# A change to a kernel

A Trainium2 kernel in raw Bass. Each change is traced through the code before it is run; then its result is given, and at the end why.

## The inputs

From the reference program:

~~~python
D_MODEL = 1024
BATCH = 1
SEQ = 512
DEPTH = 2
N_A = DEPTH // 2
N_B = DEPTH - N_A
N_HEADS = 16
HEAD_DIM = D_MODEL // N_HEADS
CONV_W = 31
FFN_DIM = 2816
FFN_CONV_W = 3
PLE_DIM = 256
Q_BLOCK = 128
LN_EPS = 1e-5
DN_ALPHA = (2.0 * DEPTH) ** 0.25
DN_BETA = (8.0 * DEPTH) ** -0.25
D_MIX = D_MODEL
GLA_HEADS = 4
GLA_DK = 64
GLA_DV = 128
GLA_WIDTH = GLA_HEADS * GLA_DV
GLA_KEY_WIDTH = GLA_HEADS * GLA_DK
GLA_GATE_RANK = 16
GLA_GATE_TEMP = 16.0
GLA_CHUNK = 64
MLA_HEADS = 4
MLA_NOPE = 128
MLA_ROPE = 64
MLA_QK = MLA_NOPE + MLA_ROPE
MLA_DV = 128
MLA_WIDTH = MLA_HEADS * MLA_DV
MLA_Q_RANK = 256
MLA_KV_RANK = 128
ROPE_THETA = 10000.0
EPS = 1e-6
IN_SPLITS = (GLA_KEY_WIDTH, GLA_KEY_WIDTH, GLA_WIDTH, GLA_GATE_RANK, GLA_WIDTH,
             MLA_Q_RANK, MLA_KV_RANK, MLA_ROPE, MLA_WIDTH)
D_IN = sum(IN_SPLITS)
_drawn_inputs = setup_inputs
def setup_inputs(seed=0):
    out = dict(first_inputs(seed))
    for name, value in second_inputs(seed + 1).items():
        if name != "x":
            out[name + "_2"] = value
    return out
def setup_inputs(seed=0):
    import zlib
    import numpy as np
    out = dict(_drawn_inputs(seed))
    spreads = {}
    factors = {'a_pw1_b': 4.223,
     'a_dw_b': 3.973,
     'a_ln_g': 7.214,
     'a_ln_b': 8.0,
     'ffn_conv_b': 6.864,
     'b_gla_gate_2': 8.0,
     'gla_norm_g_2': 4.676,
     'mla_q_norm_g_2': 8.0,
     'mla_kv_norm_g_2': 8.0,
     'q_head_g_2': 8.0,
     'k_head_g_2': 8.0}
    for name, (base, spread) in spreads.items():
        noise = np.random.default_rng([zlib.crc32(name.encode()), seed]).standard_normal(out[name].shape)
        drawn = base * np.exp(spread * noise) if base else spread * noise
        out[name] = __import__('jax').numpy.asarray(drawn.astype(out[name].dtype))
    for name, factor in factors.items():
        out[name] = (out[name] * factor).astype(out[name].dtype)
    return out
~~~

## The kernel

This version passes the check below. Parts that the changes do not touch are left out, as marked.

~~~python
from contextlib import ExitStack
import concourse.bass as bass
from concourse import mybir
ALU = mybir.AluOpType
ACT = mybir.ActivationFunctionType
AX = mybir.AxisListType
F32 = mybir.dt.float32
FR = mybir.dt.float32r
BF = mybir.dt.bfloat16
I32 = mybir.dt.int32
S = 512
D = 1024
KD = 8
# ... lines 14 to 16 left out
ALPHA = 4.0 ** 0.25
# ... lines 18 to 21 left out
LNEXP = 6
def grouped(mat, nk, cols, g):
    out = []
    for c0 in range(0, len(cols), g):
        out += [(mat, k, c) for k in range(nk) for c in cols[c0:c0 + g]]
    return out
# ... lines 28 to 32 left out
def weight_order():
    o = []
    def align():
        while len(o) % 4:
            o.append(None)
    for f in range(8):
        o.extend([("pw1", k, f) for k in range(KD)] + [("pw1", k, 8 + f) for k in range(KD)])
    o += grouped("pw2", KD, list(range(8)), 4)
    for layer in range(2):
        if layer == 1:
            o += grouped("wq", KD, list(range(8)), 4)
            o += grouped("wk", KD, list(range(8)), 4)
# ... lines 45 to 47 left out
            o += grouped("wo", KD, list(range(8)), 1)
        for f0 in range(0, 8, 4):
            o += grouped(f"pg{layer}", KD, list(range(f0, f0 + 4)), 4)
            o += grouped(f"pp{layer}", 2, list(range(f0, f0 + 4)), 1)
        o += ffn_order(layer)
        o += grouped(f"down{layer}", FT, list(range(8)), 1)
# ... lines 54 to 68 stand in the diff
def param_order():
    o = [("b1", 16), ("dww", 8 * TAPS), ("dwb", 8), ("lng", 8), ("lnb", 8), ("b2", 8)]
    for i in range(2):
        o += [(f"mixg{i}", 8), (f"mixb{i}", 8), (f"fcw{i}", 3 * FT), (f"fcb{i}", FT),
              (f"fg{i}", 8), (f"fb{i}", 8), (f"ng{i}", 8), (f"bgg{i}", 2), (f"glag{i}", 1),
              (f"mqg{i}", 2), (f"mkvg{i}", 1), (f"qgn{i}", 1), (f"qga{i}", 1), (f"qgb{i}", 1),
              (f"kgn{i}", 1), (f"kga{i}", 1), (f"kgb{i}", 1)]
    at, n = {}, 0
    for name, w in o:
        at[name] = n
        n += w
# ... lines 80 to 87 stand in the diff
        self.count = {}
    def put(self, eng, fn, *deps, inc=True, sem=None, by=1):
        sem = sem or eng
        tok = None
        if inc:
            self.count[sem] = self.count.get(sem, 0) + by
            tok = (sem, self.count[sem])
        self.items[eng].append((fn, flat(deps), sem if inc else None, by))
        return tok
    def last(self):
        return [(e, self.count[e]) for e in ("pe", "act", "dve", "pool") if e in self.count]
    def emit(self, eng, e, sems):
        seen = {}
        for fn, deps, sem, by in self.items[eng]:
            for s, v in deps:
                if seen.get(s, 0) < v:
# ... lines 104 to 122 left out
    def __init__(self, t, free=()):
        self.t = t
        self.free = list(free)
def build(nc, a, out):
# ... lines 127 to 131 left out
    def sb(stack, name, shape, dt=F32):
        return stack.enter_context(nc.sbuf_tensor(name, shape, dt))
    with ctx:
        bank = [Buf(ctx.enter_context(nc.psum_tensor(f"bank{i}", [128, 512], F32))) for i in range(8)]
        cst = sb(ctx, "cst", [128, NCONST])
        prm = sb(ctx, "prm", [128, npar])
        identb = sb(ctx, "identb", [128, 128], BF)
        msb = sb(ctx, "msb", [128, 128], BF)
        mml = sb(ctx, "mml", [128, 128], BF)
        acc_s = Buf(sb(ctx, "acc_s", [128, S]))
        acc_q = Buf(sb(ctx, "acc_q", [128, S]))
        X = sb(ctx, "X", [128, KD, S])
        XH = sb(ctx, "XH", [128, KD, S], FR)
        XL = sb(ctx, "XL", [128, KD, S], FR)
# ... lines 146 to 149 left out
        def C(name, rows=slice(0, 128)):
            o, n = CONST[name]
            return cst[rows, o:o + n]
        def P(name, j=0, rows=slice(0, 128)):
            return prm[rows, par[name] + j:par[name] + j + 1]
        def act(o, i, f, *deps, bias=None, scale=None, accum=None):
            kw = {}
            if bias is not None:
                kw["bias"] = bias
            if scale is not None:
                kw["scale"] = scale
            if accum is not None:
                kw["accum_out"] = accum
            return q.put("act", lambda e: e.activation(o, i, f, **kw), *deps)
        def stt(o, i0, s, i1, op0, op1, *deps):
            return q.put("dve", lambda e: e.scalar_tensor_tensor(out=o, in0=i0, scalar=s, in1=i1,
                                                                  op0=op0, op1=op1), *deps)
        def tt(o, i0, i1, op, *deps, eng="dve"):
            return q.put(eng, lambda e: e.tensor_tensor(o, i0, i1, op), *deps)
        def ts(o, i0, s1, s2, op0, op1, *deps, eng="dve"):
            if op1 is None:
                return q.put(eng, lambda e: e.tensor_scalar(o, i0, s1, None, op0), *deps)
            return q.put(eng, lambda e: e.tensor_scalar(o, i0, s1, s2, op0, op1), *deps)
        def cp(o, i, *deps, eng="dve"):
            return q.put(eng, lambda e: e.tensor_copy(o, i), *deps)
        def table(n):
            q.put("act", lambda e: e.add_instruction(mybir.InstLoadActFuncSet(
                name=nc.get_next_instruction_name(), engine=mybir.EngineType.Activation, act_func_set_id=n)), inc=False)
        def mm(o, l, r, start, stop, *deps, inc=False):
            return q.put("pe", lambda e: e.matmul(o, l, r, start=start, stop=stop, skip_group_check=True),
                         *deps, inc=inc)
        def dma(sem, o, i, *deps, eng="sp"):
            return q.put(eng, lambda e: e.dma_start(o, i), *deps, sem=sem, by=16)
        def split(h, l, x, *deps, hi="act"):
            if hi == "act":
                t = act(h, x, ACT.Copy, *deps)
            else:
                t = cp(h, x, *deps)
            return tt(l, x, h.bitcast(F32), ALU.subtract, t, *deps)
        t_c = dma("d_c", cst[:, :], a["consts"])
# ... lines 190 to 196 left out
        def make_unit(u):
            r, h, l = wraw[u % RAW], wh[u % SLOTS], wl[u % SLOTS]
            t1 = act(h.t[:, :], r.t[:, :], ACT.Copy, ready[("raw", u)], h.free)
            t2 = tt(l[:, :], r.t[:, :], h.t[:, :].bitcast(F32), ALU.subtract, t1, ready[("raw", u)], h.free)
# ... lines 201 to 210 left out
        def take(what, n=1):
            while order[state["pos"]] is None:
                skip()
            p = state["pos"]
# ... lines 215 to 219 left out
            state["pos"] += n
            s = u % SLOTS
            ends = state["pos"] % NU == 0
            return (wh[s].t[:, j * 128:(j + n) * 128], wl[s][:, j * 128:(j + n) * 128], ready[u], ends, wh[s])
        def skip():
            p = state["pos"]
            if p % NU == 0:
                ensure(p // NU)
# ... lines 228 to 233 stand in the diff
                xh, xl, dep = rhs(k)
                for c, b in zip(cols, banks):
                    h, l, wd, ends, slot = take((mat, k, c))
                    o = b.t[:, 0:n]
                    last = k == nk - 1
                    mm(o, h, xh, k == 0, False, wd, dep, b.free if k == 0 else None)
                    mm(o, h, xl, False, False)
                    t = mm(o, l, xh, False, last, inc=last or ends)
                    if ends:
# ... lines 243 to 248 stand in the diff
            got = [bank[(nb[0] + i) % pool] for i in range(n)]
            nb[0] += n
            return got
        def linear(mat, nk, cols, g, rhs, evac, pool=6):
            for c0 in range(0, len(cols), g):
                cc = cols[c0:c0 + g]
                bb = banks(len(cc), pool)
                for c, b, t in zip(cc, bb, group(mat, nk, cc, bb, rhs)):
                    b.free = [evac(c, b.t, t)]
        def token_major(mat, nk, c0, bb, lhs):
            toks = []
            for k in range(nk):
                h, l, wd, ends, slot = take((mat, k, c0), 4)
                xh, xl, dep = lhs(k)
                for i, b in enumerate(bb):
                    ts_ = slice(i * 128, (i + 1) * 128)
                    last = k == nk - 1
                    mm(b.t[:, :], xh[:, ts_], h, k == 0, False, wd, dep, b.free if k == 0 else None)
                    mm(b.t[:, :], xl[:, ts_], h, False, False)
                    t = mm(b.t[:, :], xh[:, ts_], l, False, last, inc=last or (ends and i == 3))
                    if last:
# ... lines 270 to 275 stand in the diff
                self.b = [Buf(sb(stack, f"{name}{i}", shape, dt), free) for i in range(n)]
                self.n = 0
            def get(self):
                self.n += 1
                return self.b[(self.n - 1) % len(self.b)]
        tmp = Ring(ctx, "tmp", 4, [128, S])
        sqr = Ring(ctx, "sqr", 2, [128, S])
        t_idb = act(identb[:, :], C("ident"), ACT.Copy, t_c)
        act(msb[:, :], C("msb"), ACT.Copy, t_c)
        act(mml[:, :], C("mml"), ACT.Copy, t_c)
        t_cb = [("act", q.count["act"])]
        class Stats:
            def __init__(self, centred=True, eng="dve"):
                self.c, self.eng, self.n = centred, eng, 0
                self.b = bank[6]
            def add(self, x, dep):
                if self.n == 0:
                    self.x0, self.d0 = x, dep
                    self.tq = act(acc_q.t[:, :], x, ACT.Square, dep, acc_q.free)
# ... lines 295 to 304 left out
            def rows(self):
# ... lines 306 to 311 left out
            def done(self, n, eps):
                m, v, r, nm = st[:, 0:4], st[:, 4:8], st[:, 8:12], st[:, 12:16]
# ... lines 314 to 322 left out
                tr = q.put("pool", lambda e: e.tensor_tensor(r, v, C("mhalf")[:, 0:4], ALU.pow), t1, t_c)
                da = tmp.get()
                idb = C("ident").unsqueeze(1).broadcast_to([128, 4, 128])
                t2 = tt(da.t[:, :].rearrange("p (j n) -> p j n", j=4), idb,
# ... lines 327 to 330 left out
                if self.c:
                    t3 = stt(nm, m, -1.0, r, ALU.mult, ALU.mult, tr)
                    db = tmp.get()
                    t4 = tt(db.t[:, :].rearrange("p (j n) -> p j n", j=4), idb,
# ... lines 335 to 339 left out
        def normalise(sx, src, dst, dh, dl, g, b, func=ACT.Identity, free=()):
# ... lines 341 to 353 left out
        xh = lambda f: XH[:, f, :]
        xl = lambda f: XL[:, f, :]
        ph = ExitStack()
# ... lines 357 to 533 left out
        s3, over = ffn(0, xt, q.last())
        xt = normalise(s3, xa, xa, xh, xl, "fg0", "fb0")
        ph = ExitStack()
        Q = sb(ph, "Q", [128, KD, S])
        K = sb(ph, "K", [128, KD, S])
        pair = {n: Ring(ph, n, 2, [128, S], FR, over) for n in ("qh", "ql", "kh", "kl")}
# ... lines 540 to 631 left out
        def sb_out(h, am, te):
            hp, r = h // 2, slice(64 * (h % 2), 64 * (h % 2) + 64)
            ob = bank[6 + hp % 2]
# ... lines 635 to 652 left out
        cur = sb_scores(0)
        so = sb_soft(0, *cur)
        prev = None
        for h in range(16):
            if h < 15:
                nxt = sb_scores(h + 1)
            if prev:
                to.append(sb_out(h - 1, *prev))
            zt = sb_sum(cur[0], so)
            if h < 15:
                so = sb_soft(h + 1, *nxt)
            prev = sb_exp(h, cur[0], zt)
            cur = nxt
        to.append(sb_out(15, *prev))
        to = to[1::2]
        s4 = Stats()
        def evac_wo(c, b, t):
            t = stt(xa(c), xa(c), ALPHA, b[:, :], ALU.mult, ALU.add, t)
            s4.add(xa(c), t)
            return t
        linear("wo", KD, list(range(8)), 1, lambda k: (xh(k), xl(k), to[k]), evac_wo)
        s4.done(D, 1e-5)
        over = q.last()
        ph.close()
        xt = normalise(s4, xa, xa, xh, xl, "mixg1", "mixb1", free=over)
        s5, over = ffn(1, xt, over)
        xt = normalise(s5, xa, xa, xh, xl, "fg1", "fb1")
# ... lines 680 to 708 stand in the diff
        gk = sb(ph, "gk", [128, 2, S])
        gv = sb(ph, "gv", [128, 4, S])
        gates = sb(ph, "gates", [128, 8, S])
        lab = sb(ph, "lab", [128, 2, S])
        eb = sb(ph, "eb", [128, 2, S])
        PT = sb(ph, "PT", [128, 4, S])
        ket = PT[:, 0:2, :].rearrange("p a (b n) -> p (a b) n", b=2)
        atm = [PT[:, 2 + i, :] for i in range(2)]
        stt_ = sb(ph, "states", [128, 2, 8, 128])
        cq = sb(ph, "cq", [128, 2, S])
        ckv = sb(ph, "ckv", [128, S])
        kpa = sb(ph, "kpa", [128, S])
# ... lines 721 to 745 stand in the diff
            s = Stats(centred=False)
            for f in range(KD):
                s.add(xa(f), xt[f])
            tprev = ("pe", q.count["pe"])
            s.done(D, 1e-6)
            ht = []
            for f in range(KD):
                u = tmp.get()
                t = stt(u.t[:, :], xa(f), P("ng" + L, f), bank[6].t[:, :], ALU.mult, ALU.mult, s.ta, u.free)
                t1 = split(xh(f), xl(f), u.t[:, :], t, tprev, xt[f])
                u.free = [t1]
                ht.append(t1)
            bank[6].free = [t]
            rh = lambda k: (xh(k), xl(k), ht[k])
            fl = over if layer == 0 else q.last()
            atf = [[q.put("dve", lambda e, i=i: e.memset(atm[i], 0.0), fl)] for i in range(2)]
            lrb = tmp.get()
            lr = lrb.t
            got = {}
            def to_sbuf(dst):
                def evac(c, b, t):
                    t = act(dst(c), b[:, :], ACT.Copy, t, fl)
                    got[c] = t
                    return t
                return evac
            def evac0(c, b, t):
                if c == 0:
                    act(kpa[0:64, :], b[0:64, :], ACT.Copy, t, fl)
                    t1 = act(kpa[64:128, :], b[0:64, :], ACT.Copy, t, fl)
                    t2 = cp(lr[64:80, :], b[64:80, :], t, t1, lrb.free)
                    for r0, r1 in ((0, 32), (32, 0), (64, 32), (96, 0)):
                        t2 = cp(kpb[r0:r0 + 32, :], b[r1:r1 + 32, :], t, t1, fl)
                    got[c] = [t1, t2]
                    return t2
# ... lines 780 to 796 stand in the diff
                u, v = tmp.get(), tmp.get()
                t = ts(u.t[:, :], b.t[:, :], P("bgg" + L, i), None, ALU.add, None, t, u.free)
                b.free = [t]
                t = stt(v.t[:, :], u.t[:, :], -1.0, u.t[:, :], ALU.mult, ALU.min, t, v.free)
                t = act(v.t[:, :], v.t[:, :], ACT.Exp, t)
                t = act(v.t[:, :], v.t[:, :], ACT.Ln, t, bias=1.0)
                t = stt(u.t[:, :], u.t[:, :], 0.0, v.t[:, :], ALU.min, ALU.subtract, t)
                v.free = [t]
                t = q.put("dve", lambda e, i=i, u=u: e.tensor_tensor_scan(
                    lab[:, i, :], C("scan"), u.t[:, :], 0.0, ALU.mult, ALU.add), t, fl)
# ... lines 807 to 813 stand in the diff
                t = act(u.t[:, :], lab[:, i, :], ACT.Exp, tb[i], u.free, scale=-0.0625)
                lc = lab[:, i, :].rearrange("p (c n) -> p c n", c=8)
                bl = lc[:, :, 63:64].broadcast_to([128, 8, 64])
                t2 = tt(v.t[:, :].rearrange("p (c n) -> p c n", c=8), bl, lc, ALU.subtract, tb[i], v.free)
                t2 = act(v.t[:, :], v.t[:, :], ACT.Exp, t2, scale=0.0625)
# ... lines 819 to 824 stand in the diff
                    t3 = q.put("pe", lambda e, o=o, x=x: e.transpose(o, x, C("ident")), t2, b.free, inc=j == 3)
                v.free = [t3]
# ... lines 827 to 861 stand in the diff
                for p in range(4):
                    c = slice(p * 128, (p + 1) * 128)
                    t = mm(b.t[:, c], gk[r, i, c], gq[r, i, c], True, True, tki[i], tqd[i],
                           b.free if p == 0 else None, inc=p == 3)
                ta_ = []
                for p in range(4):
                    c = slice(p * 128, (p + 1) * 128)
# ... lines 869 to 884 stand in the diff
                rs.free = [t]
# ... lines 886 to 910 stand in the diff
                t = act(kraw[c], b[:, :], ACT.Copy, t, tla)
# ... lines 912 to 924 stand in the diff
                t2 = stt(v.t[:, :], xb_, gb, sinT[:, :], ALU.mult, ALU.mult, deps, v.free)
                t3 = tt(dst, u.t[:, :], v.t[:, :], ALU.add, t1, t2, free)
                u.free = [t3]
                v.free = [t3]
# ... lines 929 to 985 stand in the diff
                xn[c] = t
# ... lines 987 to 993 stand in the diff
        sems = {n: ctx.enter_context(nc.semaphore("s_" + n)) for n in names}
        block = ctx.enter_context(nc.Block())
        @block.sync
        def _(e):
            q.emit("sp", e, sems)
            e.wait_ge(sems["d_o"], q.count["d_o"])
        @block.tensor
        def _(e):
            q.emit("pe", e, sems)
        @block.scalar
        def _(e):
            q.emit("act", e, sems)
        @block.vector
        def _(e):
            q.emit("dve", e, sems)
        @block.gpsimd
        def _(e):
            q.emit("pool", e, sems)
def lay_out(x):
# ... lines 1013 to 1016 left out
    for i in range(2):
# ... lines 1018 to 1024 left out
        gq, gk, gv, lr, gg, cq, ck, kp, mg = (w[:, a:b] for a, b in zip(edges, edges[1:]))
# ... lines 1026 to 1038 left out
    at, npar = param_order()
    pr = np.zeros((128, npar), np.float32)
    def put(name, v):
        v = v.reshape(-1, 128).T
        pr[:, at[name]:at[name] + v.shape[1]] = v
# ... lines 1044 to 1068 left out
    return {"wstream": ws, "params": pr, "xt": turn(f["x"][0], KD),
            "pt": np.stack([turn(f["p"][i, 0], 2) for i in range(2)]),
            "pos": np.ascontiguousarray(f["positions_2"]), "wgu": np.ascontiguousarray(f["w_gla_gate_up_2"])}
def constants():
    import numpy as np
    c = np.zeros((128, NCONST), np.float32)
    def put(name, v):
        o, n = CONST[name]
        c[:, o:o + n] = v
    i, j = np.meshgrid(np.arange(128), np.arange(128), indexing="ij")
    put("ident", i == j)
    put("ones", 1.0)
    put("tri", np.where(i >= j, -1.0, 0.0))
    put("msb", np.where(i >= j, NEG, 0.0))
    put("mml", np.where(j > i, NEG, 0.0))
    put("mgl", (i <= j) & (i // 64 == j // 64))
    put("scan", np.arange(512)[None, :] % 64 != 0)
    p = np.arange(128)[:, None]
    put("invf", np.float32(10000.0) ** (-(2.0 * (p % 32)).astype(np.float32) / np.float32(64)))
    put("sgn", np.where(p % 64 < 32, -1.0, 1.0))
# ... lines 1089 to 1094 stand in the diff
    import concourse.bacc as _bacc
    from concourse import mybir as _mybir
    from concourse.bass_utils import run_bass_kernel_spmd as _run
    nc = _bacc.Bacc("TRN2", target_bir_lowering=False, num_devices=1)
    arrays = lay_out(inputs)
    arrays["consts"] = constants()
# ... lines 1101 to 1109 left out
~~~

## The check

Each version is built for the chip and then run in the instruction-level simulator with its race detector on. The run must end, and the outputs must be finite and agree with the reference within bounds. A version can fail by a data race, a semaphore race, a deadlock, NaN or inf, wrong values, a read of memory that it has not written, or a refusal by the build. The simulator fills memory that was never written with NaN and refuses most reads of bytes that still belong to an earlier tile.

## Change 1, to the kernel above

~~~diff
--- before.py
+++ after.py
@@ -54,15 +54,15 @@
     for layer in range(2):
         align()
         o += grouped(f"in{layer}", KD, list(range(4)), 4)
-        o += grouped(f"in{layer}", KD, list(range(4, 8)), 4)
+        o += grouped(f"in{layer}", KD, list(range(12, 20)), 4)
         align()
         o += [(f"in{layer}", k, 8 + c) for k in range(KD) for c in range(4)]
-        o += grouped(f"in{layer}", KD, list(range(12, 20)), 1)
-        o += grouped(f"uq{layer}", 2, list(range(8)), 1)
-        o += grouped(f"ukv{layer}", 1, list(range(4)), 1)
+        o += grouped(f"in{layer}", KD, list(range(4, 8)), 4)
+        o += grouped(f"uq{layer}", 2, [4, 5, 6, 7, 0, 1, 2, 3], 4)
+        o += grouped(f"ukv{layer}", 1, list(range(4)), 4)
         align()
         o += [(f"ukv{layer}", 0, 4 + c) for c in range(4)]
-        o += grouped(f"out{layer}", KD, list(range(8)), 1)
+        o += grouped(f"out{layer}", KD, list(range(8)), 4)
     while len(o) % NU:
         o.append(None)
     return o
@@ -80,8 +80,8 @@
     return at, n
 CONST = {"ident": (0, 128), "ones": (128, 128), "tri": (256, 128), "msb": (384, 128), "mml": (512, 128),
          "mgl": (640, 128), "scan": (768, 512), "invf": (1280, 1), "sgn": (1281, 1), "mhalf": (1282, 8),
-         "one": (1290, 1), "epsr": (1291, 1)}
-NCONST = 1292
+         "one": (1290, 1), "epsr": (1291, 1), "lnsc": (1292, 1)}
+NCONST = 1293
 class Queue:
     def __init__(self):
         self.items = {e: [] for e in ("pe", "act", "dve", "pool", "sp")}
@@ -228,6 +228,18 @@
             state["pos"] += 1
             if state["pos"] % NU == 0:
                 wh[(p // NU) % SLOTS].free = [("pe", q.count["pe"])]
+        chains = []
+        def step():
+            if chains:
+                c = chains.pop(0)
+                try:
+                    next(c)
+                    chains.append(c)
+                except StopIteration:
+                    pass
+        def drain():
+            while chains:
+                step()
         def group(mat, nk, cols, banks, rhs, n=S):
             toks = []
             for k in range(nk):
@@ -243,6 +255,8 @@
                         slot.free = [t]
                     if last:
                         toks.append(t)
+                if (k + 1) * len(cols) % 4 == 0:
+                    step()
             return toks
         nb = [0]
         def banks(n, pool=6):
@@ -270,6 +284,7 @@
                         toks.append(t)
                 if ends:
                     slot.free = [t]
+                step()
             return toks
         class Ring:
             def __init__(self, stack, name, n, shape, dt=F32, free=()):
@@ -680,29 +695,37 @@
         ph = ExitStack()
         cosT = sb(ph, "cosT", [128, S])
         sinT = sb(ph, "sinT", [128, S])
-        ang, rr, kk = tmp.get(), tmp.get(), tmp.get()
-        posi = rr.t[:, :].bitcast(I32)
-        t = dma("d_pos", posi, a["pos"].partition_broadcast(128), rr.free)
-        t = cp(ang.t[:, :], posi, t, ang.free)
-        rr.free = [t]
-        t = ts(ang.t[:, :], ang.t[:, :], C("invf"), None, ALU.mult, None, t)
-        MAGIC = 12582912.0
-        TP1, TP2, TP3 = 6.28125, 0.0019340515136718750, 1.2556659146679e-06
-        for dst, quarter, shift in ((sinT, 0.0, 0.0), (cosT, 0.25, 1.5707963267948966)):
-            t1 = ts(kk.t[:, :], ang.t[:, :], 0.15915494309189535, quarter, ALU.mult, ALU.add, t, kk.free)
-            t1 = ts(kk.t[:, :], kk.t[:, :], MAGIC, None, ALU.add, None, t1)
-            t1 = ts(kk.t[:, :], kk.t[:, :], -MAGIC, None, ALU.add, None, t1)
-            t1 = stt(rr.t[:, :], kk.t[:, :], -TP1, ang.t[:, :], ALU.mult, ALU.add, t1, rr.free)
-            t1 = stt(rr.t[:, :], kk.t[:, :], -TP2, rr.t[:, :], ALU.mult, ALU.add, t1)
-            t1 = stt(rr.t[:, :], kk.t[:, :], -TP3, rr.t[:, :], ALU.mult, ALU.add, t1)
-            if shift:
-                t1 = ts(rr.t[:, :], rr.t[:, :], shift, None, ALU.add, None, t1)
-            t1 = ts(rr.t[:, :], rr.t[:, :], 3.1415925, -3.1415925, ALU.min, ALU.max, t1)
-            t2 = act(dst[:, :], rr.t[:, :], ACT.Sin, t1, over)
+        t_rope = []
+        def rope_tables():
+            ang, rr, kk = sqr.get(), acc_s, acc_q
+            posi = rr.t[:, :].bitcast(I32)
+            t = dma("d_pos", posi, a["pos"].partition_broadcast(128), rr.free)
+            yield
+            yield
+            t = cp(ang.t[:, :], posi, t, ang.free)
+            t = ts(ang.t[:, :], ang.t[:, :], C("invf"), None, ALU.mult, None, t)
+            magic = 12582912.0
+            p1, p2, p3 = 6.28125, 0.0019340515136718750, 1.2556659146679e-06
+            for dst, quarter, shift in ((sinT, 0.0, 0.0), (cosT, 0.25, 1.5707963267948966)):
+                t1 = ts(kk.t[:, :], ang.t[:, :], 0.15915494309189535, quarter, ALU.mult, ALU.add, t, kk.free)
+                t1 = ts(kk.t[:, :], kk.t[:, :], magic, None, ALU.add, None, t1)
+                yield
+                t1 = ts(kk.t[:, :], kk.t[:, :], -magic, None, ALU.add, None, t1)
+                t1 = stt(rr.t[:, :], kk.t[:, :], -p1, ang.t[:, :], ALU.mult, ALU.add, t1)
+                yield
+                t1 = stt(rr.t[:, :], kk.t[:, :], -p2, rr.t[:, :], ALU.mult, ALU.add, t1)
+                t1 = stt(rr.t[:, :], kk.t[:, :], -p3, rr.t[:, :], ALU.mult, ALU.add, t1)
+                yield
+                if shift:
+                    t1 = ts(rr.t[:, :], rr.t[:, :], shift, None, ALU.add, None, t1)
+                t1 = ts(rr.t[:, :], rr.t[:, :], 3.1415925, -3.1415925, ALU.min, ALU.max, t1)
+                t = t2 = act(dst[:, :], rr.t[:, :], ACT.Sin, t1, over)
+                kk.free = [t1]
+                yield
             rr.free = [t2]
-            kk.free = [t1]
-        t_rope = ts(sinT[:, :], sinT[:, :], C("sgn"), None, ALU.mult, None, t2)
-        ang.free = [t_rope]
+            t1 = ts(sinT[:, :], sinT[:, :], C("sgn"), None, ALU.mult, None, t2)
+            ang.free = [t1]
+            t_rope.append(t1)
         R128 = slice(0, 128)
         wgu = sb(ph, "wgu", [128, 256])
         gq = sb(ph, "gq", [128, 2, S])
@@ -721,25 +744,21 @@
         kpb = sb(ph, "kpb", [128, S])
         cqh, cql, ckh, ckl = XH[:, 4:6, :], XL[:, 4:6, :], XH[:, 6, :], XL[:, 6, :]
         qr, kr = eb, kpb
+        rn = [0]
         rmq = Ring(ph, "rmq", 2, [128, S], free=over)
-        qn = sb(ph, "qn", [128, S])
-        kn = sb(ph, "kn", [128, S])
-        qrh = sb(ph, "qrh", [128, S])
-        krh = sb(ph, "krh", [128, S])
+        krh = sb(ph, "krh", [128, 2, S])
         sm = sb(ph, "sm", [128, 64])
-        def rms_rows(pairs, n, gdeps=()):
-            b = bank[7]
-            for i, (x, rows, dep) in enumerate(pairs):
-                s = sqr.get()
-                t = act(s.t[rows, :], x, ACT.Square, dep, s.free)
-                t = mm(b.t[:, :], C("ones", rows), s.t[rows, :], i == 0, i == len(pairs) - 1, t,
-                       b.free if i == 0 else None, inc=True)
-                s.free = [t]
+        def rms_rows(parts, n, scaled=False):
+            b = bank[6 + rn[0] % 2]
+            rn[0] += 1
+            for i, (x, rows, dep) in enumerate(parts):
+                t = mm(b.t[:, :], C("ones", rows), x, i == 0, i == len(parts) - 1, dep,
+                       b.free if i == 0 else None, inc=i == len(parts) - 1)
             r = rmq.get()
-            t = act(r.t[:, :], b.t[:, :], ACT.Ln, t, r.free, t_c, scale=1.0 / n, bias=C("epsr"))
-            b.free = [t]
-            t = act(r.t[:, :], r.t[:, :], ACT.Exp, t, scale=-0.5)
-            return r, t
+            t1 = act(r.t[:, :], b.t[:, :], ACT.Ln, t, r.free, t_c, scale=1.0 / n, bias=C("epsr"))
+            b.free = [t1]
+            t2 = act(r.t[:, :], r.t[:, :], ACT.Exp, t1, t_c, scale=-0.5, bias=C("lnsc") if scaled else None)
+            return r, t2, t
         for layer in range(2):
             L = str(layer)
             t_wgu = dma(f"d_g{layer}", wgu[64:80, :], a["wgu"][layer], over if layer == 0 else q.last())
@@ -780,17 +799,18 @@
                 dst = ckv[:, :] if c == 1 else cq[:, c - 2, :]
                 return to_sbuf(lambda c: dst)(c, b, t)
             linear("in" + L, KD, [0, 1, 2, 3], 4, rh, evac0)
-            linear("in" + L, KD, [4, 5, 6, 7], 4, rh,
-                   to_sbuf(lambda c: gq[:, c - 4, :] if c < 6 else gk[:, c - 6, :]))
-            bb = banks(4)
-            tgv = []
-            for i, t in enumerate(token_major("in" + L, KD, 8, bb, rh)):
-                t = act(gv[:, i, :], bb[i].t[:, :], ACT.Copy, t, fl)
-                bb[i].free = [t]
-                tgv.append(t)
-            tb, teb = [None, None], [None, None]
-            for i in range(2):
-                b, = banks(1)
+            def evac_gate(c, b, t):
+                t = act(gates[:, c - 12, :], b[:, :], ACT.Silu, t, fl)
+                got[c] = t
+                return t
+            if layer == 0:
+                chains.append(rope_tables())
+            linear("in" + L, KD, list(range(12, 20)), 4, rh, evac_gate)
+            drain()
+            table(LNEXP)
+            tb, teb, tcn = [None, None], [None, None], {}
+            def forget(i):
+                b = bank[6 + i]
                 t = mm(b.t[:, :], wgu[64:80, i * 128:(i + 1) * 128], lr[64:80, :], True, True, got[0], t_wgu,
                        b.free, inc=True)
                 lrb.free = [t]
@@ -807,7 +827,40 @@
                 u.free = [t]
                 tb[i] = t
                 teb[i] = act(eb[:, i, :], lab[:, i, :], ACT.Exp, t, fl, scale=0.0625)
-            tqd, tki, tke = [None] * 2, [None] * 2, [None] * 2
+                yield
+            def low_rank():
+                sq = [sqr.get(), sqr.get()]
+                ps = [act(sq[k].t[:, :], cq[:, k, :], ACT.Square, got[2 + k], sq[k].free) for k in range(2)]
+                yield
+                rs, t, tm = rms_rows([(sq[k].t[:, :], R128, ps[k]) for k in range(2)], 256)
+                sq[0].free = sq[1].free = [tm]
+                yield
+                for k in range(2):
+                    t1 = tcn[k] = stt(cq[:, k, :], cq[:, k, :], P("mqg" + L, k), rs.t[:, :], ALU.mult, ALU.mult, t)
+                rs.free = [t1]
+                sq = sqr.get()
+                t = act(sq.t[:, :], ckv[:, :], ACT.Square, got[1], sq.free)
+                yield
+                rs, t, tm = rms_rows([(sq.t[:, :], R128, t)], 128)
+                sq.free = [tm]
+                yield
+                tcn[2] = stt(ckv[:, :], ckv[:, :], P("mkvg" + L), rs.t[:, :], ALU.mult, ALU.mult, t)
+                rs.free = [tcn[2]]
+            chains.append(forget(0))
+            chains.append(forget(1))
+            chains.append(low_rank())
+            bb = banks(4)
+            tgv = []
+            for i, t in enumerate(token_major("in" + L, KD, 8, bb, rh)):
+                t = act(gv[:, i, :], bb[i].t[:, :], ACT.Copy, t, fl)
+                bb[i].free = [t]
+                tgv.append(t)
+            linear("in" + L, KD, [4, 5, 6, 7], 4, rh,
+                   to_sbuf(lambda c: gq[:, c - 4, :] if c < 6 else gk[:, c - 6, :]))
+            drain()
+            tx_free = ("pe", q.count["pe"])
+            mt = {}
+            tqd, tki, tke, vb = [None] * 2, [None] * 2, [None] * 2, [None] * 2
             for i in range(2):
                 tqd[i] = stt(gq[:, i, :], gq[:, i, :], 0.125, eb[:, i, :], ALU.mult, ALU.mult, got[4 + i], teb[i])
                 u, v = tmp.get(), tmp.get()
@@ -819,6 +872,10 @@
                 t2 = tt(v.t[:, :], v.t[:, :], gk[:, i, :], ALU.mult, t2, got[6 + i])
                 tki[i] = tt(gk[:, i, :], gk[:, i, :], u.t[:, :], ALU.mult, t, t2)
                 u.free = [tki[i]]
+                vb[i] = (v, t2)
+            ob, oa = {}, {}
+            def gla_turn(i):
+                v, t2 = vb[i]
                 b, = banks(1)
                 for j in range(4):
                     o, x = b.t[:, j * 128:(j + 1) * 128], v.t[:, j * 128:(j + 1) * 128]
@@ -827,35 +884,7 @@
                 t4 = cp(ket[:, :, i * 128:(i + 1) * 128], b.t[:, :].rearrange("p (j n) -> p j n", j=4), t3, fl)
                 b.free = [t4]
                 tke[i] = t4
-            tst = [[None] * 8 for _ in range(2)]
-            for i in range(2):
-                tst[i][0] = q.put("pool", lambda e, i=i: e.memset(stt_[:, i, 0, :], 0.0), fl)
-                for n in range(7):
-                    if n % 4 == 0:
-                        be, bo = banks(2)
-                        for m in range(n, min(n + 4, 7)):
-                            r = slice(64 * (m % 2), 64 * (m % 2) + 64)
-                            b, c = (be, bo)[m % 2], (m % 4) // 2 * 256
-                            t = mm(b.t[:, c:c + 256], ket[r, m // 2, i * 128:(i + 1) * 128],
-                                   gv[r, m // 2, i * 256:(i + 1) * 256], True, True, tke[i], tgv, b.free, inc=True)
-                    b, c = (be, bo)[n % 2], (n % 4) // 2 * 256
-                    o = b.t[:, c:c + 256]
-                    for hh in range(2):
-                        rr_ = slice(64 * hh, 64 * hh + 64)
-                        t2 = stt(stt_[rr_, i, n + 1, :], stt_[rr_, i, n, :], eb[rr_, i, 64 * n + 63:64 * n + 64],
-                                 o[rr_, 128 * hh:128 * hh + 128], ALU.mult, ALU.add, t, tst[i][n], teb[i], fl)
-                        if hh == 0:
-                            t1 = t2
-                    b.free = [t2]
-                    tst[i][n + 1] = [t1, t2]
-            def evac_gate(c, b, t):
-                t = act(gates[:, c - 12, :], b[:, :], ACT.Silu, t, fl)
-                got[c] = t
-                return t
-            linear("in" + L, KD, list(range(12, 20)), 1, rh, evac_gate)
-            tx_free = ("pe", q.count["pe"])
-            mt = {}
-            for h in range(4):
+            def gla_scores(h):
                 i, r = h // 2, slice(64 * (h % 2), 64 * (h % 2) + 64)
                 at = atm[h % 2]
                 b, = banks(1)
@@ -869,16 +898,25 @@
                     ta_.append(q.put("dve", lambda e, at=at, b=b, c=c: e.copy_predicated(
                         at[:, c], C("mgl").bitcast(I32), b.t[:, c]), t, atf[h % 2]))
                 b.free = [ta_[-1]]
+                oa[h] = ta_
+            def gla_out(h):
+                i, r = h // 2, slice(64 * (h % 2), 64 * (h % 2) + 64)
+                at = atm[h % 2]
                 b, = banks(1)
                 for p in range(4):
                     c = slice(p * 128, (p + 1) * 128)
-                    mm(b.t[:, c], gv[:, p, h * 128:(h + 1) * 128], at[:, c], p == 0, False, ta_, tgv,
+                    mm(b.t[:, c], gv[:, p, h * 128:(h + 1) * 128], at[:, c], p == 0, False, oa[h], tgv,
                        b.free if p == 0 else None)
                 for n in range(8):
                     c = slice(n * 64, n * 64 + 64)
                     t = mm(b.t[:, c], stt_[r, i, n, :], gq[r, i, c], False, n == 7, tst[i], inc=n == 7)
                 atf[h % 2] = [t]
-                rs, t1 = rms_rows([(b.t[:, :], R128, t)], 128)
+                sq = sqr.get()
+                ob[h] = (b, sq, act(sq.t[:, :], b.t[:, :], ACT.Square, t, sq.free))
+            def gla_norm(h):
+                b, sq, t = ob[h]
+                rs, t1, tm = rms_rows([(sq.t[:, :], R128, t)], 128)
+                sq.free = [tm]
                 u = tmp.get()
                 t = stt(u.t[:, :], b.t[:, :], P("glag" + L), rs.t[:, :], ALU.mult, ALU.mult, t1, u.free)
                 b.free = [t]
@@ -886,25 +924,67 @@
                 t = tt(u.t[:, :], u.t[:, :], gates[:, h, :], ALU.mult, t, got[12 + h])
                 mt[h] = split(xh(h), xl(h), u.t[:, :], t, tx_free)
                 u.free = [mt[h]]
-            rs, t = rms_rows([(cq[:, 0, :], R128, got[2]), (cq[:, 1, :], R128, got[3])], 256)
-            tcq = []
-            for k in range(2):
-                t1 = stt(cq[:, k, :], cq[:, k, :], P("mqg" + L, k), rs.t[:, :], ALU.mult, ALU.mult, t)
-                tcq.append(split(cqh[:, k, :], cql[:, k, :], cq[:, k, :], t1, tx_free))
-            rs.free = [t1]
-            rs, t = rms_rows([(ckv[:, :], R128, got[1])], 128)
-            t1 = stt(ckv[:, :], ckv[:, :], P("mkvg" + L), rs.t[:, :], ALU.mult, ALU.mult, t)
-            rs.free = [t1]
-            tck = split(ckh, ckl, ckv[:, :], t1, tx_free)
-            tla = q.last()
+            tst = [[None] * 8 for _ in range(2)]
+            ub = {}
+            def gla_updates(i, n0):
+                pair = banks(2)
+                for m in range(n0, min(n0 + 4, 7)):
+                    r = slice(64 * (m % 2), 64 * (m % 2) + 64)
+                    b, c = pair[m % 2], (m % 4) // 2 * 256
+                    t = mm(b.t[:, c:c + 256], ket[r, m // 2, i * 128:(i + 1) * 128],
+                           gv[r, m // 2, i * 256:(i + 1) * 256], True, True, tke[i], tgv, b.free, inc=True)
+                    ub[i, m] = (b, b.t[:, c:c + 256])
+                for m in range(n0, min(n0 + 4, 7)):
+                    ub[i, m] += (t,)
+            def gla_states(n0):
+                for n in range(n0, min(n0 + 4, 7)):
+                    for i in range(2):
+                        b, o, t = ub[i, n]
+                        for hh in range(2):
+                            rr_ = slice(64 * hh, 64 * hh + 64)
+                            t2 = stt(stt_[rr_, i, n + 1, :], stt_[rr_, i, n, :], eb[rr_, i, 64 * n + 63:64 * n + 64],
+                                     o[rr_, 128 * hh:128 * hh + 128], ALU.mult, ALU.add, t, tst[i][n], teb[i], fl)
+                            if hh == 0:
+                                t1 = t2
+                        b.free = [t2]
+                        tst[i][n + 1] = [t1, t2]
+            for i in range(2):
+                tst[i][0] = q.put("pool", lambda e, i=i: e.memset(stt_[:, i, 0, :], 0.0), fl)
+            gla_turn(0)
+            gla_turn(1)
+            gla_scores(0)
+            gla_updates(0, 0)
+            gla_updates(1, 0)
+            gla_scores(1)
+            gla_states(0)
+            gla_updates(0, 4)
+            gla_updates(1, 4)
+            gla_states(4)
+            tcq = [split(cqh[:, k, :], cql[:, k, :], cq[:, k, :], tcn[k], tx_free) for k in range(2)]
+            tck = split(ckh, ckl, ckv[:, :], tcn[2], tx_free)
+            gla_out(0)
+            gla_scores(2)
+            gla_out(1)
+            gla_norm(0)
+            gla_scores(3)
+            gla_out(2)
+            gla_norm(1)
+            gla_out(3)
+            tla = [("pe", q.count["pe"]), ("dve", q.count["dve"]), ("act", q.count["act"])]
             qraw = [gq[:, 0, :], gq[:, 1, :], gk[:, 0, :], gk[:, 1, :]]
-            ra, rb = cq, eb
+            rb = eb
             def evac_q(c, b, t):
                 dst = qraw[c] if c < 4 else (lab[:, c - 4, :] if c < 6 else rb[:, c - 6, :])
                 t = act(dst, b[:, :], ACT.Copy, t, tla)
                 got[("q", c)] = t
                 return t
-            linear("uq" + L, 2, list(range(8)), 1, lambda k: (cqh[:, k, :], cql[:, k, :], tcq[k]), evac_q)
+            def last_norms():
+                gla_norm(2)
+                yield
+                gla_norm(3)
+                yield
+            chains.append(last_norms())
+            linear("uq" + L, 2, [4, 5, 6, 7, 0, 1, 2, 3], 4, lambda k: (cqh[:, k, :], cql[:, k, :], tcq[k]), evac_q)
             kraw = [stt_[:, 0, 0:4, :], stt_[:, 0, 4:8, :], stt_[:, 1, 0:4, :], stt_[:, 1, 4:8, :]]
             kraw = [x.rearrange("p c n -> p (c n)") for x in kraw]
             def evac_k(c, b, t):
@@ -912,13 +992,7 @@
                 got[("k", c)] = t
                 return t
             rk = lambda k: (ckh, ckl, tck)
-            linear("ukv" + L, 1, list(range(4)), 1, rk, evac_k)
-            bb = banks(4)
-            tmv = []
-            for i, t in enumerate(token_major("ukv" + L, 1, 4, bb, rk)):
-                t = act(gv[:, i, :], bb[i].t[:, :], ACT.Copy, t, tla)
-                bb[i].free = [t]
-                tmv.append(t)
+            linear("ukv" + L, 1, list(range(4)), 4, rk, evac_k)
             def rope(dst, xa_, xb_, ga, gb, deps, free):
                 u, v = tmp.get(), tmp.get()
                 t1 = stt(u.t[:, :], xa_, ga, cosT[:, :], ALU.mult, ALU.mult, deps, u.free, t_rope)
@@ -929,57 +1003,94 @@
                 return t3
             tkr = rope(kr[:, :], kpa[:, :], kpb[:, :], P("kga" + L), P("kgb" + L), got[0], fl)
             tqr = [rope(qr[:, i, :], lab[:, i, :], rb[:, i, :], P("qga" + L), P("qgb" + L),
-                        [got[("q", 4 + i)], got[("q", 6 + i)]], fl) for i in range(2)]
-            SC = 192 ** -0.5
-            hfree = fl
+                        [got[("q", 4 + i)], got[("q", 6 + i)]], tla) for i in range(2)]
+            tsk = tt(kpa[:, :], kpa[:, :], kpa[:, :], ALU.mult, tkr)
+            tsq = [tt(lab[:, i, :], lab[:, i, :], lab[:, i, :], ALU.mult, tqr[i]) for i in range(2)]
+            tqk = [[] for _ in range(4)]
+            def norm_square(h, key):
+                raw = kraw[h] if key else qraw[h]
+                sq = sqr.get()
+                return raw, sq, tt(sq.t[:, :], raw, raw, ALU.mult, got[("k" if key else "q", h)], sq.free)
+            def norm_head(h, key, raw, sq, t):
+                r = slice(64 * (h % 2), 64 * (h % 2) + 64)
+                side = (kpa[r, :], r, tsk) if key else (lab[r, h // 2, :], r, tsq[h // 2])
+                rs, t, tm = rms_rows([(sq.t[:, :], R128, t), side], 192, scaled=not key)
+                sq.free = [tm]
+                t1 = stt(raw, raw, P(("kgn" if key else "qgn") + L), rs.t[:, :], ALU.mult, ALU.mult, t)
+                if key:
+                    t2 = tt(krh[r, h // 2, :], kr[r, :], rs.t[r, :], ALU.mult, t, tkr, fl)
+                else:
+                    t2 = tt(qr[r, h // 2, :], qr[r, h // 2, :], rs.t[r, :], ALU.mult, t, tqr[h // 2])
+                rs.free = [t2]
+                tqk[h] += [t1, t2]
+            def norms():
+                prev = None
+                for h in range(4):
+                    for key in (False, True):
+                        cur = (h, key) + norm_square(h, key)
+                        if prev:
+                            norm_head(*prev)
+                        prev = cur
+                norm_head(*prev)
+            bb = banks(4)
+            tmv = []
+            for i, t in enumerate(token_major("ukv" + L, 1, 4, bb, rk)):
+                t = act(gv[:, i, :], bb[i].t[:, :], ACT.Copy, t, tla)
+                bb[i].free = [t]
+                tmv.append(t)
+            drain()
+            norms()
             ptf = tla
-            for h in range(4):
+            items = [(h, qb) for h in range(4) for qb in range(4)]
+            pp, tpt = {}, [[] for _ in range(4)]
+            def att_scores(j):
+                h, qb = items[j]
                 r = slice(64 * (h % 2), 64 * (h % 2) + 64)
-                rs, t = rms_rows([(qraw[h], R128, got[("q", h)]), (lab[r, h // 2, :], r, got[("q", 4 + h // 2)])], 192)
-                t1 = stt(qn[:, :], qraw[h], P("qgn" + L), rs.t[:, :], ALU.mult, ALU.mult, t, hfree)
-                t2 = tt(qrh[r, :], qr[r, h // 2, :], rs.t[r, :], ALU.mult, t, tqr, hfree)
-                rs.free = [t2]
-                rs, t = rms_rows([(kraw[h], R128, got[("k", h)]), (kpa[0:64, :], slice(0, 64), got[0])], 192)
-                t3 = stt(kn[:, :], kraw[h], P("kgn" + L), rs.t[:, :], ALU.mult, ALU.mult, t, hfree)
-                t4 = tt(krh[r, :], kr[r, :], rs.t[r, :], ALU.mult, t, tkr, hfree)
-                rs.free = [t4]
-                tqk = [t1, t2, t3, t4]
-                tpt = []
-                for qb in range(4):
-                    n = 128 * (qb + 1)
-                    qs = slice(qb * 128, qb * 128 + 128)
-                    b, = banks(1)
-                    mm(b.t[:, 0:n], qn[:, qs], kn[:, 0:n], True, False, tqk, b.free)
-                    mm(b.t[:, 0:n], qrh[r, qs], krh[r, 0:n], False, False)
-                    t = mm(b.t[:, qs], identb[:, :], mml[:, :], False, True, t_cb, inc=True)
-                    j = 4 * ((4 * h + qb) % 4)
-                    mx, nm, sumr, rc = (sm[:, j + i_ * 16:j + i_ * 16 + 1] for i_ in range(4))
-                    t = q.put("dve", lambda e, mx=mx, b=b, n=n: e.reduce_max(mx, b.t[:, 0:n], AX.X), t, fl)
-                    t = ts(nm, mx, -SC, None, ALU.mult, None, t)
-                    p = tmp.get()
-                    t = act(p.t[:, 0:n], b.t[:, 0:n], ACT.Exp, t, p.free, bias=nm, scale=SC, accum=sumr)
-                    b.free = [t]
-                    t = q.put("dve", lambda e, rc=rc, sumr=sumr: e.reciprocal(rc, sumr), t)
-                    t = ts(p.t[:, 0:n], p.t[:, 0:n], rc, None, ALU.mult, None, t)
-                    b, = banks(1)
-                    for kb in range(qb + 1):
-                        o, x = b.t[:, kb * 128:(kb + 1) * 128], p.t[:, kb * 128:(kb + 1) * 128]
-                        t1 = q.put("pe", lambda e, o=o, x=x: e.transpose(o, x, C("ident")), t, b.free, inc=kb == qb)
-                    p.free = [t1]
-                    t = act(PT[:, 0:qb + 1, qs], b.t[:, 0:n].rearrange("p (k n) -> p k n", n=128), ACT.Copy, t1, ptf)
-                    b.free = [t]
-                    tpt.append(t)
-                hfree = [("pe", q.count["pe"])]
+                n, qs = 128 * (qb + 1), slice(qb * 128, qb * 128 + 128)
                 b, = banks(1)
+                mm(b.t[:, 0:n], qraw[h][:, qs], kraw[h][:, 0:n], True, False, tqk[h], b.free)
+                mm(b.t[:, 0:n], qr[r, h // 2, qs], krh[r, h // 2, 0:n], False, False)
+                t = mm(b.t[:, qs], identb[:, :], mml[:, :], False, True, t_cb, inc=True)
+                c = 3 * j
+                nm, sumr, rc = (sm[:, c + i_:c + i_ + 1] for i_ in range(3))
+                t = q.put("dve", lambda e: e.reduce_max(nm, b.t[:, 0:n], AX.X, negate=True), t, fl)
+                p = tmp.get()
+                t = act(p.t[:, 0:n], b.t[:, 0:n], ACT.Exp, t, p.free, bias=nm, accum=sumr)
+                b.free = [t]
+                t = q.put("dve", lambda e: e.reciprocal(rc, sumr), t)
+                pp[j] = (p, ts(p.t[:, 0:n], p.t[:, 0:n], rc, None, ALU.mult, None, t))
+            def att_turn(j):
+                h, qb = items[j]
+                n, qs = 128 * (qb + 1), slice(qb * 128, qb * 128 + 128)
+                p, t = pp[j]
+                b, = banks(1)
+                for kb in range(qb + 1):
+                    o, x = b.t[:, kb * 128:(kb + 1) * 128], p.t[:, kb * 128:(kb + 1) * 128]
+                    t1 = q.put("pe", lambda e, o=o, x=x: e.transpose(o, x, C("ident")), t, b.free, inc=kb == qb)
+                p.free = [t1]
+                t = act(PT[:, 0:qb + 1, qs], b.t[:, 0:n].rearrange("p (k n) -> p k n", n=128), ACT.Copy, t1, ptf)
+                b.free = [t]
+                tpt[h].append(t)
+            def att_out(h):
+                b = bank[6 + h % 2]
                 for kb in range(4):
                     t = mm(b.t[:, kb * 128:S], gv[:, kb, h * 128:(h + 1) * 128], PT[:, kb, kb * 128:S], kb == 0, kb == 3,
-                           tpt, tmv, b.free if kb == 0 else None, inc=kb == 3)
-                ptf = [t]
+                           tpt[h], tmv, b.free if kb == 0 else None, inc=kb == 3)
                 u = tmp.get()
-                t = tt(u.t[:, :], b.t[:, :], gates[:, 4 + h, :], ALU.mult, t, got[16 + h], u.free)
-                b.free = [t]
-                mt[4 + h] = split(xh(4 + h), xl(4 + h), u.t[:, :], t, tx_free)
+                tu = tt(u.t[:, :], b.t[:, :], gates[:, 4 + h, :], ALU.mult, t, got[16 + h], u.free)
+                b.free = [tu]
+                mt[4 + h] = split(xh(4 + h), xl(4 + h), u.t[:, :], tu, ("pe", q.count["pe"]))
                 u.free = [mt[4 + h]]
+                return [t]
+            for j in range(16 + 3):
+                if j < 16:
+                    att_scores(j)
+                if 2 <= j < 18:
+                    att_turn(j - 2)
+                if j >= 5 and (j - 5) % 4 == 1 or j == 18:
+                    h = (j - 5) // 4
+                    if len(tpt[h]) == 4 and 4 + h not in mt:
+                        ptf = att_out(h)
             xn = [None] * KD
             def evac_out(c, b, t):
                 t = tt(xa(c), xa(c), b[:, :], ALU.add, t)
@@ -987,7 +1098,7 @@
                 if layer == 1:
                     dma("d_o", a["o"][:, c * S:(c + 1) * S], xa(c), t)
                 return t
-            linear("out" + L, KD, list(range(8)), 1, lambda k: (xh(k), xl(k), mt[k]), evac_out)
+            linear("out" + L, KD, list(range(8)), 4, lambda k: (xh(k), xl(k), mt[k]), evac_out)
             xt = xn
         ph.close()
         names = sorted({s for s in q.count})
@@ -1089,6 +1200,7 @@
     put("mhalf", -0.5)
     put("one", 1.0)
     put("epsr", 1e-6)
+    put("lnsc", -0.5 * np.log(192.0))
     return c
 def kernel(**inputs):
     import numpy as _np
~~~

### Trace

1. The diff, hunk by hunk.
- `weight_order`: gates (12–19) move ahead, `in` 4–7 come after the token-major block; `uq`, `ukv`, `out` go in groups of 4.
- `CONST`: `lnsc` at column 1292, `NCONST` 1293.
- `chains`, `step`, `drain`; `step()` called inside `group` and `token_major`.
- Rope tables become a generator over `sqr`, `acc_s`, `acc_q`, semaphore `d_pos`.
- `qn`, `kn`, `qrh` go, `krh` becomes `[128, 2, S]`; `rms_rows` alternates banks 6 and 7.
- `forget`, `low_rank` become chains; the GLA splits into turn, scores, updates, states, out, norm.
- MLA norms run in place on `gq`, `gk`, `stt_`, `eb`; attention is pipelined over 16 items through `PT`, `sm`, `tmp`, banks 0–5, with `att_out` on banks 6–7.
- `out` in groups of 4; `lnsc` is filled.

2. Weight order against use. The calls run in 0–3, in 12–19 by 4, token-major 8, in 4–7, uq `[4, 5, 6, 7, 0, 1, 2, 3]`, ukv 0–3, ukv token-major, out by 4. The list has the same sequence, and 32, 64, 32, 32, 16, 4 are all multiples of 4. Closed.

3. Could a chain deadlock the queues? Every token comes from a `put` already made, so each wait points backwards in program order. No cycle can form.

4. Rope tables. `posi` is a view of `acc_s`; the `cp` waits for the DMA token, and later writes to `rr` hang on `t1`, which hangs on that `cp`. The second trip starts from `t = t2 = act(...)`, so the Sin has read `rr` before it is rewritten. `ang` holds one `sqr` slot, and no other `sqr.get()` is made before `drain()`. `t_rope` is a list that `flat` receives in `rope`, after it was filled. Closed.

5. `forget` and `tmp` (4 slots). `lrb` is slot 0, `forget(0)` takes 1 and 2, `forget(1)` takes 3 and 0. The last is `lrb` itself, whose `lrb.free = [t]` was set by the matmul just before. The only yield is at the end, so the bodies do not interleave. In the next loop u0, v0, u1, v1 are four different slots; v0 and v1 are released in `gla_turn` before `gla_norm` takes another. Closed.

6. Are banks held across the GLA overrun? Counting from the layer's start: linears and token-major use 0–19, turns 20 and 21, scores(0) 22, updates 23–26, scores(1) 27, updates 28–31, out(0) 32, scores(2) 33, out(1) 34, scores(3) 35, out(2) 36, out(3) 37. Updates 28–31 reuse the residues of 22–25, after `gla_states(0)` set their `free`. Number 38 reuses 32, released by `gla_norm(0)`. The first uq group takes 38–41, residues 2–5; out(2) and out(3) hold residues 0 and 1. The second uq group takes 42–45, residues 0–3, but the first group has stepped twice (k = 0 and 1), running `gla_norm(2)` and `gla_norm(3)`, which set `b.free = [t]`. Closed.

7. `atm` reuse: scores(2) waits for `atf[0]`, set by `gla_out(0)`, issued before it; scores(3) waits for `gla_out(1)` likewise. `gla_out(0)` follows `gla_states(4)`, so `tst[i]` is full. `tla` is taken after `gla_out(3)`, whose last matmul increments, so overwriting `gq`, `gk`, `stt_`, `eb` and `gv` is ordered after their readers. Closed.

8. Norms. `tsk` squares both halves of `kpa`; rows 64–127 were written by `evac0` as a copy of 0–63, so `kpa[r]` gives the same sum. `tsq[i]` follows `tqr[i]`, which reads `lab`. Each `norm_square` has one `sqr` slot while the previous one is live, two in all. `lnsc` gives the factor 192^-0.5 on q, replacing `scale=SC`. `krh` rows `r`, column `h // 2`, are written per head before `att_scores` via `tqk[h]`. `sm` columns reach 3·15 + 2 = 47 < 64. Closed.

9. `tmp` in attention. At trip j, scores(j) takes a slot and turn(j-2) frees one; at most three are live, and the `u` of `att_out` takes and releases the fourth. The `reduce_max` lambda captures locals of its own call. Closed.

10. `PT` in attention. The tile has one copy, `[128, 4, S]`, for all heads. Writer: `t = act(PT[:, 0:qb + 1, qs], ..., t1, ptf)`. Reader: `att_out`, with `PT[:, kb, kb * 128:S]`, waiting for `tpt[h]`. Guard against overwrite: `ptf`, which begins as `tla` and changes only at `ptf = att_out(h)`. Does each `att_out(h)` come before the first turn of head h+1?

Trips: j = 2, 3, 4, 5 run turns 0, 1, 2, 3, all head 0, so `tpt[0]` has 4 entries at j = 5. The call condition `(j - 5) % 4 == 1` is false at j = 5 (0) and true at j = 6. At j = 6 the loop first runs `att_scores(6)`, then `att_turn(4)`, and only then `att_out(0)`. Item 4 is (h = 1, qb = 0): its copy writes `PT[:, 0:1, 0:128]` with `ptf` still equal to `tla`.

11. Is that write ordered with the read in `att_out(0)` by something else? On PE, the transposes of turn 4 come before the `att_out(0)` matmuls. The ACT copy waits for those transposes through `t1`, so it may start only as PE moves on to `att_out(0)`. The matmul at kb = 0 reads `PT[:, 0, 0:512]`, covering columns 0–127. It waits for `tpt[0]`, whose largest ACT value is turn 3's copy, and for `tmv` and the bank-6 `b.free`, both older. Nothing makes PE wait for the copy of turn 4, nor makes that copy wait for PE's read. The Trainium skill states that engines run in parallel and synchronise only through semaphores; none covers this pair. The write and the read are unordered, and in program order the write even comes first, so a wait of PE for that copy would merely give head 0 the probabilities of head 1.

12. Other heads: j = 10 runs turn 8 (h = 2, qb = 0) before `att_out(1)`, and j = 14 runs turn 12 before `att_out(2)`: the same fault. At j = 18 no turn runs and `att_out(3)` is clean. The `mt[4 + h]` splits wait for the PE count, after the uq and ukv reads of `XH` 4–6; closed.

13. Weighing. The net SBUF change is a decrease, and no operand was found illegal. The only fault is the `PT` overwrite, first met in layer 0 at j = 6. The missing order is a fact of the waits on every schedule, so the race detector should report ACT's write of `PT[:, 0, 0:128]` against PE's read. Wrong values would follow, but only behind that report. The forecast is a data race.

Verdict before the run: it fails with a data race (chance of passing: 4 in 100).

### Result

The version failed with a data race.

~~~text
RaceCondition: Single-core race (core 0)
WRITE(PT) without proper synchronization with prior op READ(PT) which is PE instruction #6599, but this WRITE is only synchronized with PE instructions through #6598.
Prior Instruction I-7995 :  PE Matmult wait:S[s_act]>=1074 out=[dt.float32@bank6_set:[[512, 128], [1, 512]]] in=[dt.float32@PT_set:[[2048, 128], [1, 512]], dt.float32@gv_set:[[2048, 128], [1, 128]]] start_tensor_calc=True stop_tensor_calc=False tile_size=(128, 128) tile_position=(0, 0) 
Current Instruction I-11493 : ACT Activation wait:S[s_pe]>=609 out=[dt.float32@PT_set:[[2048, 128], [1, 128]]] in=[dt.float32@bank5_set:[[512, 128], [1, 128]], 0, 1, 0] func=ActivationFunctionType.Copy  update:S[s_act]++1
~~~

## Trying a fix

Steps 10 and 11 found this: I-7995 is the bank6 matmul of `att_out` reading `PT` as PE #6599; I-11493 is the 128-column copy of `att_turn`, covered only through #6598. The repair is to issue `att_out(h)` before head h+1's first turn; swapping the calls keeps the pipeline distance.

~~~diff
--- before.py
+++ after.py
@@ -1086,10 +1086,10 @@
                 if j < 16:
                     att_scores(j)
-                if 2 <= j < 18:
-                    att_turn(j - 2)
                 if j >= 5 and (j - 5) % 4 == 1 or j == 18:
                     h = (j - 5) // 4
                     if len(tpt[h]) == 4 and 4 + h not in mt:
                         ptf = att_out(h)
+                if 2 <= j < 18:
+                    att_turn(j - 2)
             xn = [None] * KD
             def evac_out(c, b, t):
~~~

At j = 6, 10 and 14 `att_out` now precedes the next head's turn, which waits for it through `ptf`; j = 18 has no turn. Each `tpt[h]` is full one trip earlier. In `tmp`, the `u` at j = 6 takes item 3's slot, released at j = 5, and `att_scores(7)` takes item 4's, released after it. No storage or bank is added. The remaining risk is a hidden fault in the large rewrite or its left-out lines. Chance of passing: 85 in 100.

The patched version passed the check.

The run confirms that issuing `att_out(h)` ahead of head h+1's first turn removes the race, and the check then finds no second fault; the patched version was not run on a chip. The patch cures the fault. The `PT` copy of that turn now waits for the previous head's `att_out` matmuls, and the rest of the pipeline stays.

## Why change 1 failed

With one copy of `PT` for all heads, a write of the next head must be ordered after the previous head's reads of the same bytes. In this code that order comes through `ptf`, so `att_out(h)` must be queued, and its token stored in `ptf`, before head h+1's first turn is queued. Before the change, `ptf = [t]` closed each head before the next began. The Trainium skill's page "Trainium Architecture — The Big Picture" calls unsynchronised access to the same memory a real hazard, so results on a chip could be wrong as well.

The trace in hindsight. The forecast was right, by the true cause; steps 10 and 11 decided it. Step 6 is false in part: "Updates 28–31 reuse the residues of 22–25, after `gla_states(0)` set their `free`". `gla_states(0)` frees 23 to 26; number 22 is the bank of scores(0), freed in `gla_scores` by `b.free = [ta_[-1]]`. The bank is still released in time. Step 12's same fault at j = 10 and j = 14 is absent from the patched version, where `att_out` stands ahead of the turn in every trip that has both. Step 3 assumes that the left-out weight code also only waits backwards. The patched version, differing only in this loop, supports the closures of steps 2 to 9 under the check.

To carry over. When a per-head loop is flattened into a pipeline around a single-copy buffer, find the trip where the next head's first write meets the previous head's read, and check that the write waits for a token that covers the reads of the bytes it overwrites.
